# A change to a kernel

A Trainium2 kernel in raw Bass. Each change is traced through the code before it is run; then its result is given, and at the end why.

## The inputs

From the reference program:

~~~python
D_MODEL = 1024
BATCH = 1
SEQ = 1024
DEPTH = 1
DEC_BATCH = 1
DEC_SEQ = 512
PAST_LEN = 128
HEAD_DIM = 64
NA_HEADS = 8
WG_HEADS = 8
WG_KV_HEADS = 2
WG_GROUP = WG_HEADS // WG_KV_HEADS
NA_WIDTH = NA_HEADS * HEAD_DIM
WG_WIDTH = WG_HEADS * HEAD_DIM
WG_KV_WIDTH = WG_KV_HEADS * HEAD_DIM
MIX_WIDTH = NA_WIDTH + WG_WIDTH
IN_WIDTH = 3 * NA_WIDTH + WG_WIDTH + 2 * WG_KV_WIDTH
D_FF = -(-8 * D_MODEL // (3 * 256)) * 256
GRID_W = 64
NA_WIN_ROWS = 8
NA_WIN_COLS = 16
N_META = 16
WINDOW = 128
BLOCK = 128
T5_BUCKETS = 32
T5_MAX_DIST = 128
EPS = 1e-6
NEG_INF = -1e30
SPLITS = (NA_WIDTH, 2 * NA_WIDTH, 3 * NA_WIDTH, 3 * NA_WIDTH + WG_WIDTH,
          3 * NA_WIDTH + WG_WIDTH + WG_KV_WIDTH)
kernel_name = "hybrid_na_swa_encoder"
_drawn_inputs = setup_inputs
def setup_inputs(seed: int = 0) -> dict:
    key = jax.random.key(seed)
    ks = jax.random.split(key, 20)
    f32 = jnp.float32
    def nrm(k, shape, scale):
        return jax.random.normal(k, shape, f32) * scale
    def gain(k, shape):
        return 1.0 + 0.02 * jax.random.normal(k, shape, f32)
    return {
        "x_prompt": nrm(ks[0], (BATCH, SEQ, D_MODEL), 1.0),
        "x_sample": nrm(ks[1], (DEC_BATCH, DEC_SEQ, D_MODEL), 1.0),
        "meta_tokens": nrm(ks[2], (N_META, D_MODEL), 1.0),
        "t5_table": nrm(ks[3], (T5_BUCKETS, WG_HEADS), 0.1),
        "norm1_g": gain(ks[4], (DEPTH, D_MODEL)),
        "w_in": nrm(ks[5], (DEPTH, D_MODEL, IN_WIDTH), D_MODEL ** -0.5),
        "qn_a_g": gain(ks[6], (DEPTH, HEAD_DIM)),
        "kn_a_g": gain(ks[7], (DEPTH, HEAD_DIM)),
        "rpb_a": nrm(ks[8], (DEPTH, NA_HEADS, 2 * NA_WIN_ROWS - 1, 2 * NA_WIN_COLS - 1), 0.1),
        "qn_b_g": gain(ks[9], (DEPTH, HEAD_DIM)),
        "kn_b_g": gain(ks[10], (DEPTH, HEAD_DIM)),
        "sink_b": nrm(ks[11], (DEPTH, WG_HEADS), 0.5),
        "outn_a_g": gain(ks[12], (DEPTH, NA_WIDTH)),
        "outn_b_g": gain(ks[13], (DEPTH, WG_WIDTH)),
        "w_out": nrm(ks[14], (DEPTH, MIX_WIDTH, D_MODEL), MIX_WIDTH ** -0.5),
        "norm2_g": gain(ks[15], (DEPTH, D_MODEL)),
        "w_gate": nrm(ks[16], (DEPTH, D_MODEL, D_FF), D_MODEL ** -0.5),
        "w_up": nrm(ks[17], (DEPTH, D_MODEL, D_FF), D_MODEL ** -0.5),
        "w_down": nrm(ks[18], (DEPTH, D_FF, D_MODEL), D_FF ** -0.5),
    }
def setup_inputs(seed=0):
    import zlib
    import numpy as np
    out = dict(_drawn_inputs(seed))
    spreads = {}
    factors = {'qn_a_g': 4.822,
     'kn_a_g': 5.285,
     'qn_b_g': 4.968,
     'kn_b_g': 4.933,
     'sink_b': 8.0,
     'outn_a_g': 15.765,
     'outn_b_g': 15.586,
     'norm2_g': 5.117,
     't5_table': 3.443,
     'rpb_a': 3.094}
    for name, (base, spread) in spreads.items():
        noise = np.random.default_rng([zlib.crc32(name.encode()), seed]).standard_normal(out[name].shape)
        drawn = base * np.exp(spread * noise) if base else spread * noise
        out[name] = __import__('jax').numpy.asarray(drawn.astype(out[name].dtype))
    for name, factor in factors.items():
        out[name] = (out[name] * factor).astype(out[name].dtype)
    return out
~~~

## The kernel

This version passes the check below. Parts that the changes do not touch are left out, as marked.

~~~python
from contextlib import ExitStack
import numpy as np
import concourse.bass as bass
from concourse import mybir
F32 = mybir.dt.float32
F32R = mybir.dt.float32r
ALU = mybir.AluOpType
ACT = mybir.ActivationFunctionType
P = 128
D = 1024
KT = D // P
SEG = 512
NSEG = 3
# ... lines 14 to 23 left out
KEYS = MK + WIN
# ... lines 25 to 45 left out
def hybrid_encoder_layer(nc, x_prompt, x_sample, meta_tokens, t5_table, norm1_g, w_in, qn_a_g, kn_a_g,
# ... lines 47 to 57 left out
        return nc.alloc_sbuf_tensor_at(name, list(shape), dtype, offset=BASE + offset)
# ... lines 59 to 69 left out
    ident = r("ident", [P, P])
    head_mean = r("head_mean", [P, P])
    eps = r("eps", [P, 1])
# ... lines 73 to 77 left out
    ssq = r("ssq", [P, 13])
    rms = r("rms", [P, 13])
    group_rms = [r(f"group_rms{i}", [P, 2]) for i in range(2)]
    small = r.offset
    qm = r("qm", [P, NSEG, KT, SEG])
    qm_at = [small + g * KT * SEG * 4 for g in range(NSEG)]
# ... lines 84 to 115 left out
    s2 = Region(qm_at[2])
    qs = {"prompt": [[s2(f"qs_p{i}{j}", [P, 2 * SEG], F32R) for j in "hl"] for i in range(2)]}
    s2 = Region(v_at + 4 * 640 * 4)
    qs["sample"] = [[s2(f"qs_s{i}{j}", [P, SEG], F32R) for j in "hl"] for i in range(2)]
    bias = [s(f"bias{i}", [P, 3, KEYS]) for i in range(2)]
# ... lines 121 to 127 left out
    bdh, bdl = s("bdh", [P, SEG], F32R), s("bdl", [P, SEG], F32R)
# ... lines 129 to 131 left out
    s = Region(qm_at[2] + KT * SEG * 4)
    woh, wol = s("woh", [P, KT, D], F32R), s("wol", [P, KT, D], F32R)
    woraw = [s(f"woraw{i}", [P, D]) for i in range(2)]
# ... lines 135 to 140 stand in the diff
    y_at -= y_at % 32
# ... lines 142 to 154 stand in the diff
    line_a_dram = nc.dram_tensor("line_a_dram", [6, NA, LEN_A], F32, kind="Internal").ap()
    line_b_dram = nc.dram_tensor("line_b_dram", [3, NA, LEN_B], F32, kind="Internal").ap()
    table_a = nc.dram_tensor("table_a", [2, 3, NA, P, WIN], F32, kind="Internal").ap()
    table_b = nc.dram_tensor("table_b", [3, NA, P, KEYS], F32, kind="Internal").ap()
    with ExitStack() as ctx:
        bank = [ctx.enter_context(nc.psum_tensor(f"bank{i}", [P, 512], F32)) for i in range(8)]
        def sem(name):
            return ctx.enter_context(nc.semaphore(name))
# ... lines 163 to 192 left out
        root_done = sem("root_done")
# ... lines 194 to 196 left out
        k_lo = sem("k_lo")
        v_turned = sem("v_turned")
        v_hi = sem("v_hi")
        v_lo = sem("v_lo")
# ... lines 201 to 236 left out
        y_in = sem("y_in")
        ms_hi = sem("ms_hi")
        ms_lo = sem("ms_lo")
        mix_mm = sem("mix_mm")
        mix_add = sem("mix_add")
# ... lines 242 to 253 stand in the diff
        gate_hi = sem("gate_hi")
        gate_lo = sem("gate_lo")
# ... lines 256 to 259 left out
        gate_mm = sem("gate_mm")
# ... lines 261 to 268 left out
        def wait(eng, s, v):
            if not isinstance(v, int) or v > 0:
                eng.wait_ge(s, v)
        def waits_apart(eng, *waits):
            for s, v in waits:
                wait(eng, s, v)
            eng.sem_inc(passed[eng.engine], 1)
        def phase_end(eng, k):
            eng.drain().then_inc(phase_done, 1)
            eng.wait_ge(phase_done, 5 * k)
# ... lines 279 to 281 left out
            return pe.matmul(out, lhs[1], rhs[0], start=False, stop=stop, skip_group_check=True)
        def f32(ap):
# ... lines 284 to 290 stand in the diff
            first = 0 if g == 0 else 5 + 4 * (g - 1)
            src = x_of["sample"] if g == 2 else x_of["prompt"]
            t0 = 0 if g == 2 else g * SEG
            tiles = [(first + i, P, i * P, src[t0 + i * P:t0 + (i + 1) * P, :]) for i in range(4)]
            if g == 0:
                tiles.append((first + 4, META, SEG, meta_tokens[:, :]))
            return tiles
        def pairs(eng, body):
# ... lines 299 to 305 stand in the diff
            if kind == "q":
                return i * P + (0 if slot == 0 else 1536)
            if kind == "kv":
                return i * P + (512 if slot == 0 else 1024)
            return 2048 if slot == 0 else 2176
        def normed_number(g, kind, slot, i):
            return 13 * g + (2 * i + slot if kind == "q" else i + 8 if kind == "kv" else 12)
        def v_number(g, kind, i):
            return 5 * g + (i if kind == "kv" else 4)
        def units(g, kind, slot):
            u = [(0, SEG, bank[slot], bank[4 + slot])]
            if g == 0 and kind != "q":
                u.append((SEG, META, bank[2 + slot], bank[5]))
            return u
        def v_turns(g, kind):
            v = raw[1]
            if kind == "kvb" or g == 2:
                return [(v[:, t * P:(t + 1) * P], P, bank[6], t * P) for t in range(4)]
            return [(v[:, t * 64:(t + 1) * 64], 64, bank[6 + t // 4], (t % 4) * P) for t in range(8)]
# ... lines 325 to 445 left out
        def steps(eng, at_, step):
            def body(p, before):
                for hh in range(2):
                    for t in range(at_.nt):
                        step(p, hh, t, True, hh == 1 or before)
# ... lines 451 to 463 left out
        def mix_tile(i, slot):
            flat = qm[:, :, :, :].rearrange("p g k c -> p g (k c)")
            seg = flat[:, bass.ds(i // 2, 1), :].rearrange("p o (k c) -> p (o k) c", k=KT)
            return seg[:, :, bass.ds((i % 2) * 2 * P + slot * P, P)]
# ... lines 468 to 474 left out
        def _(sp):
            def norm_first(g):
                for m, rows, _, src in norm_tiles(g)[:3]:
                    sp.dma_start(xt[g][m % 3][0:rows, :], src).then_inc(x_in[m % 3], 16)
                sp.dma_start(g1[g][:, :], norm1_g.broadcast_to((P, D))).then_inc(g_in, 16)
# ... lines 480 to 500 left out
            with nc.allow_non_contiguous_dma("bias rows of 31 and per-head gains"):
                norm_first(0)
                first_weights(0)
                sp.dma_start(ident[:, :], c_ident).then_inc(const_in, 16)
# ... lines 505 to 509 left out
                sp.dma_start(sink[:, :], sink_b.broadcast_to((P, NA))).then_inc(const_in, 16)
# ... lines 511 to 549 left out
            def attention_loads(a):
# ... lines 551 to 576 left out
                phase_end(sp, END_OF[f"att{a}"])
            first_weights(1)
            norm_rest(1)
            phase_end(sp, END_OF["norm1"])
            weight_loads(1)
            phase_end(sp, END_OF["proj1"])
# ... lines 583 to 587 left out
            phase_end(sp, END_OF["norm2"])
            weight_loads(2)
            phase_end(sp, END_OF["proj2"])
            for a in (2, 3):
                attention_loads(a)
# ... lines 593 to 603 stand in the diff
                for dst, src, s_in, s_free in ((graw, gate_cols[:, :, bass.ds(f * P, P)], gate_in, gate_lo),
                                               (uraw, up_cols[:, :, bass.ds(f * P, P)], up_in, up_lo)):
                    if not first:
# ... lines 607 to 610 left out
                sp.dma_start(draw[:, :, :].rearrange("p k c -> p (k c)"),
                             w_down[0, bass.ds(f * P, P), :]).then_inc(down_in, 16)
            ffn_loads(0, True)
            with sp.Fori(1, NF) as f:
# ... lines 615 to 621 left out
        def _(pool):
            pool.memset(line_a[:, :], 0.0).then_inc(line_zero, 1)
            def project(g):
                def weight_lo(it):
                    for slot in range(2):
                        pool.wait_ge(w_hi, 18 * g + it * 2 + slot + 1)
                        pool.tensor_tensor(wl[slot][:, :, :], wraw[slot][:, :, :], f32(wh[slot][:, :, :]),
                                           ALU.subtract).then_inc(w_lo, 1)
                def body(it, kind, i):
                    if kind != "kvb":
                        weight_lo(it + 1)
# ... lines 633 to 636 left out
            def attention(a):
# ... lines 638 to 647 left out
                def masks(p, hh):
# ... lines 649 to 653 left out
                    for k in range(3):
                        b_, r_, m_ = (x.rearrange(order, k=3, c=A.cols) for x, order in (
# ... lines 656 to 693 left out
                phase_end(pool, END_OF[f"att{a}"])
# ... lines 695 to 701 left out
            for k in range(1, KT, 2):
                pool.wait_ge(wo_lo, k)
                pool.wait_ge(wo_hi, k + 1)
                pool.tensor_tensor(wol[:, k, :], woraw[k % 2][:, :], f32(woh[:, k, :]), ALU.subtract
                                   ).then_inc(wo_lo, 1)
            with pool.Fori(0, 6) as i:
                for slot in range(2):
                    waits_apart(pool, (ms_hi, i * 2 + slot + 1))
# ... lines 710 to 716 stand in the diff
                    pool.wait_ge(s_hi, f + 1)
                    pool.tensor_tensor(lo[:, :, :], rw[:, :, :], f32(hi[:, :, :]), ALU.subtract).then_inc(s_lo, 1)
            with pool.Fori(0, NF) as f:
                ffn(f, False)
        @blk.scalar
        def _(act):
            def lay_out_a(q):
                R, W = GEO["prompt" if q == 0 else "sample"]
                for c in range(W):
                    src = line_a_dram[3 * q, 0:1, PAD_A + (R - 1) * 3 * W - c:][0]
                    src = bass.AP(src.tensor, src.offset, [[LEN_A, 3 * NA], [-3 * W, R], [1, WIN]])
                    dst = table_a[q].rearrange("k h (r c) j -> (k h) r c j", c=W)[:, :, c, :]
                    act.dma_start(dst, src).then_inc(table_a_out[q], 16)
            def lay_out_b():
                for k0, n, off in ((0, MK, P - 1), (MK, WIN, LEN_BM + P - 1)):
                    src = line_b_dram[0, 0:1, off:][0]
                    src = bass.AP(src.tensor, src.offset, [[LEN_B, 3 * NA], [-1, P], [1, n]])
                    dst = table_b[:, :, :, k0:k0 + n].rearrange("k h p c -> (k h) p c")
                    act.dma_start(dst, src).then_inc(table_b_out, 16)
            def norm(g):
# ... lines 737 to 743 left out
                for k, (m, rows, c0, _) in enumerate(tiles):
                    act.wait_ge(x_in[m % 3], 16 * (m // 3 + 1))
                    act.activation(junk1[0:rows, :], xt[g][m % 3][0:rows, :], ACT.Square,
                                   accum_out=ssq[0:rows, m:m + 1]).then_inc(ss_done, 1)
                    act.wait_ge(ss_done, m + 1)
                    act.activation(rms[0:rows, m:m + 1], ssq[0:rows, m:m + 1], ACT.Sqrt, bias=eps[0:rows, :],
                                   scale=1.0 / D).then_inc(rms_done, 1)
# ... lines 751 to 756 left out
            def weight_hi(g, it, slot, free):
# ... lines 758 to 760 left out
                act.activation(wh[slot][:, :, :], wraw[slot][:, :, :], ACT.Copy).then_inc(w_hi, 1)
            def project(g):
                sq, rt = sq_of[g // 2], rt_of[g // 2]
                def body(it, kind, i):
                    normed_slots = (0, 1) if kind == "q" else (0,)
                    j0 = normed_number(g, kind, 0, i)
                    for slot in range(2):
# ... lines 768 to 772 left out
                        wait(act, normed, j0 - 1 if kind == "q" and slot == 0 and not isinstance(i, int) else j0)
                        if slot in normed_slots:
                            for u0, w, b, _ in us:
                                act.activation(raw[slot][:, u0:u0 + w], b[:, 0:w], ACT.Copy)
# ... lines 777 to 783 stand in the diff
                                src = src.rearrange("p (r t c) -> p t r c", r=8, c=W)
                                dst = dst.rearrange("p (t r c) -> p t r c", r=8, c=W)
                            op = act.activation(dst, src, ACT.Copy)
                            if g == 0:
                                src = us[1][2][:, 0:META].rearrange("p (o c) -> p o c", o=1)
                                op = act.activation(vtm[:, :].rearrange("p (o c) -> p o c", o=8),
                                                    src.broadcast_to((P, 8, META)), ACT.Copy)
                            op.then_inc(v_copied, 1)
# ... lines 792 to 798 stand in the diff
                    if kind != "q":
                        act.wait_ge(v_turned, v_number(g, kind, i) + 1)
                        for src, hi, _ in v_dests(g, kind, i):
                            op = act.activation(hi, src, ACT.Copy)
                        if g == 0:
                            c = 4 * P if kind == "kvb" else i * P
                            op = act.activation(vmh[:, bass.ds(c, P)], bank[5][:, 0:P], ACT.Copy)
                        op.then_inc(v_hi, 1)
                        act.wait_ge(normed, j0 + 1)
                        for x, hi, _, _ in k_parts(g, kind, i):
                            op = act.activation(hi, x, ACT.Copy)
                        op.then_inc(k_hi, 1)
                    if isinstance(it, int) and it == 0 and g < 2:
                        with nc.allow_non_contiguous_dma("runs of bias lines"):
# ... lines 813 to 819 left out
            def attention(a):
# ... lines 821 to 834 left out
                def step(p, hh, t, now, before):
# ... lines 836 to 842 left out
                    if b:
# ... lines 844 to 849 left out
                        wait(act, pv_done, m - b[2] + last_block - ago * nt + 1)
# ... lines 851 to 854 left out
                    if b:
                        m = A.tile(*b)
                        waits_apart(act, (inv_done, m + 1))
                        if b[2] == 0:
                            wait(act, m_turned, A.head(b[0], b[1]) - 1)
# ... lines 860 to 862 left out
                    if t == 2 and before:
# ... lines 864 to 866 left out
                        act.activation(pmh[0:rows, :], bank[2][0:rows, WIN:WIN + P], ACT.Copy).then_inc(m_hi, 1)
# ... lines 868 to 873 left out
                    if now and t == 3:
                        h = A.tile(p, hh, 0)
                        waits_apart(act, (pv_done, h if A.seq == "prompt" else h - nt))
                        act.activation(A.v_stage(hh)[0], A.v_of(p, hh)[0], ACT.Copy).then_inc(v_staged, 1)
# ... lines 878 to 894 left out
            for k in range(KT):
                act.wait_ge(wo_in[k % 2], 16 * (k // 2 + 1))
                act.activation(woraw[k % 2][:, :], woraw[k % 2][:, :], ACT.Copy,
                               scale=out_gain[:, k:k + 1]).then_inc(wo_scaled, 1)
                act.wait_ge(wo_scaled, k + 1)
                act.activation(woh[:, k, :], woraw[k % 2][:, :], ACT.Copy).then_inc(wo_hi, 1)
            def mix_hi(i, slot, first=False):
                if not first:
                    act.wait_ge(mix_mm, (i - 1) * 4 + slot * 2 + 2)
                act.activation(msh[slot][:, :, :], mix_tile(i, slot), ACT.Copy).then_inc(ms_hi, 1)
                if not first or slot:
                    waits_apart(act, (o_sum, i * 2 + slot))
                act.activation(osq[:, :, :], mix_tile(i, slot), ACT.Square).then_inc(o_sq, 1)
                act.wait_ge(o_ss, i * 2 + slot + 1)
                if not first:
                    act.wait_ge(mix_add, (i - 1) * 4 + slot * 2 + 2)
                act.activation(group_rms[slot][:, :], bank[6][:, 0:2], ACT.Sqrt, bias=eps[:, :], scale=2.0 / D
# ... lines 912 to 922 stand in the diff
                mix_hi(1, slot)
                mix_ss(0, slot, slot == 0)
            with act.Fori(2, 6) as i:
# ... lines 926 to 950 stand in the diff
                    act.wait_ge(gate_mm, f * 3 + u + 1)
                    if not first:
                        act.wait_ge(act_lo, (f - 1) * 3 + u + 1)
                    act.activation(act_f[:, u * SEG:(u + 1) * SEG], bank[u][:, :], ACT.Silu
                                   ).then_inc(silu_done, 1)
                if not last:
                    split_hi(graw, gh, gate_in, gate_mm, f * 3 + 3, f + 1, gate_hi)
                split_hi(draw, dh, down_in, down_mm, None if first else f * 24, f, down_hi)
                for u in range(3):
# ... lines 960 to 962 left out
                    act.activation(acth[:, u * SEG:(u + 1) * SEG], act_f[:, u * SEG:(u + 1) * SEG], ACT.Copy
                                   ).then_inc(act_hi, 1)
            ffn(0, True, False)
            with act.Fori(1, NF - 1) as f:
# ... lines 967 to 969 left out
        def _(dve):
            dve.memset(eps[:, :], EPS).then_inc(eps_ready, 1)
# ... lines 972 to 982 left out
            def norm(g):
                tiles = norm_tiles(g)
                dve.wait_ge(g_in, 16 * (g + 1))
                def evac(m, rows, c0):
                    for b in range(2):
# ... lines 988 to 990 left out
                        dve.tensor_tensor(htl[sl], src, f32(hth[sl]), ALU.subtract).then_inc(turned_lo, 1)
                for k, (m, rows, c0, _) in enumerate(tiles):
                    dve.wait_ge(rms_done, m + 1)
                    dve.reciprocal(rms[0:rows, m:m + 1], rms[0:rows, m:m + 1]).then_inc(rinv_done, 1)
                    dve.wait_ge(rinv_done, m + 1)
                    x = xt[g][m % 3][0:rows, :]
                    dve.scalar_tensor_tensor(out=x, in0=x, scalar=rms[0:rows, m:m + 1], in1=g1[g][0:rows, :],
                                             op0=ALU.mult, op1=ALU.mult).then_inc(xn_done, 1)
# ... lines 999 to 1004 left out
            def project(g):
                sq, rt = sq_of[g // 2], rt_of[g // 2]
                def body(it, kind, i):
                    for slot in (0, 1) if kind == "q" else (0,):
                        j = normed_number(g, kind, slot, i)
                        us = units(g, kind, slot)
                        dve.wait_ge(root_done, j + 1)
                        for u0, w, _, _ in us:
                            op = dve.reciprocal(rt[slot][:, u0:u0 + w], rt[slot][:, u0:u0 + w])
                        op.then_inc(recip_done, 1)
                        dve.wait_ge(recip_done, j + 1)
                        for u0, w, _, _ in us:
                            if kind == "q":
                                out = qm[:, g, bass.ds(i + 4 * slot, 1), :].rearrange("p o c -> p (o c)")
                                gain = gains[:, 2 * slot:2 * slot + 1]
                            else:
                                out = rt[slot][:, u0:u0 + w]
                                gain = gains[:, 1:2] if kind == "kv" else gains[:, 3:4]
                            op = dve.scalar_tensor_tensor(out=out, in0=raw[slot][:, u0:u0 + w], scalar=gain,
                                                          in1=rt[slot][:, u0:u0 + w], op0=ALU.mult, op1=ALU.mult)
                        op.then_inc(normed, 1)
                    if kind != "q":
                        dve.wait_ge(v_hi, v_number(g, kind, i) + 1)
                        for src, hi, lo in v_dests(g, kind, i):
                            op = dve.tensor_tensor(lo, src, f32(hi), ALU.subtract)
                        if g == 0:
                            c = 4 * P if kind == "kvb" else i * P
                            op = dve.tensor_tensor(vml[:, bass.ds(c, P)], bank[5][:, 0:P],
                                                   f32(vmh[:, bass.ds(c, P)]), ALU.subtract)
                        op.then_inc(v_lo, 1)
                        dve.wait_ge(k_hi, v_number(g, kind, i) + 1)
                        for x, _, lo, native in k_parts(g, kind, i):
                            op = dve.tensor_tensor(lo, x, f32(native), ALU.subtract)
                        op.then_inc(k_lo, 1)
                pairs(dve, body)
                phase_end(dve, END_OF[f"proj{g}"])
            def attention(a):
# ... lines 1042 to 1053 left out
                def biases(p, hh):
                    if A.group == "B":
# ... lines 1056 to 1058 left out
                        dve.memset(bias[hh][:, :, META + 1:MK], MASKED).then_inc(bias_full, 1)
# ... lines 1060 to 1069 left out
                def step(p, hh, t, now, before):
# ... lines 1071 to 1089 left out
                    if t == 3 and before:
                        rows = META * nt
                        dve.wait_ge(m_hi, A.head(*head_before(p, hh)) + 1)
                        dve.tensor_tensor(pml[0:rows, :], bank[2][0:rows, WIN:WIN + P], f32(pmh[0:rows, :]),
                                          ALU.subtract).then_inc(m_lo, 1)
                    b = back(A, p, hh, t, 3, now, before)
                    if b:
                        dve.wait_ge(p_hi, A.tile(*b) + 1)
                        hi, lo = A.pt_out(b[1], b[2])
                        dve.tensor_tensor(lo, bank[2 + b[2] % 2][:, 0:WIN].rearrange("p (k c) -> p k c", c=P),
                                          f32(hi), ALU.subtract).then_inc(p_lo, 1)
                    if now and hh == 1 and t == 3:
                        double_q(p + 1, 0)
                    if hh == 0 and t == 0 and before:
                        double_q(p, 1)
                steps(dve, A, step)
                phase_end(dve, END_OF[f"att{a}"])
# ... lines 1107 to 1114 left out
                attention(a)
            for k in range(0, KT, 2):
                wait(dve, wo_lo, k)
# ... lines 1118 to 1125 stand in the diff
                                      mybir.AxisListType.X, ALU.add).then_inc(o_sum, 1)
# ... lines 1127 to 1132 stand in the diff
                        yt = yt.rearrange("p o c -> p (o c)")
                        for group in range(2):
                            if group:
                                dve.wait_ge(mix_part, i * 4 + slot * 2 + half + 1)
                            op = dve.scalar_tensor_tensor(
# ... lines 1138 to 1171 stand in the diff
                        dve.wait_ge(down_mm, f * 24 + 2 * t + half + 1)
                        yt = y[:, t, half * 512:half * 512 + 512]
                        dve.tensor_tensor(yt, down_bank(t, half)[:, :], yt, ALU.add).then_inc(y_add, 1)
            def ffn(f, first):
                if not first:
                    add_down(f - 1)
                for u in range(3):
                    dve.wait_ge(up_mm, f * 3 + u + 1)
                    dve.wait_ge(silu_done, f * 3 + u + 1)
                    a_ = act_f[:, u * SEG:(u + 1) * SEG]
                    dve.tensor_tensor(a_, UP_BANKS[u][:, :], a_, ALU.mult).then_inc(act_done, 1)
                for u in range(3):
                    dve.wait_ge(act_hi, f * 3 + u + 1)
                    c = slice(u * SEG, (u + 1) * SEG)
                    dve.tensor_tensor(actl[:, c], act_f[:, c], f32(acth[:, c]), ALU.subtract).then_inc(act_lo, 1)
            ffn(0, True)
            with dve.Fori(1, NF) as f:
# ... lines 1189 to 1191 left out
        def _(pe):
# ... lines 1193 to 1199 left out
            def norm(g):
                for m, rows, _, _ in norm_tiles(g):
                    pe.wait_ge(xn_done, m + 1)
                    for b in range(2):
                        wait(pe, turned_lo, 2 * (m - 2) + b + 1)
                        for k in range(4):
                            c = (4 * b + k) * P
                            op = pe.transpose(bank[2 * (m % 2) + b][:, k * rows:(k + 1) * rows],
                                              xt[g][m % 3][0:rows, c:c + P], ident[0:rows, 0:rows])
# ... lines 1209 to 1211 left out
                phase_end(pe, END_OF[f"norm{g}"])
            def project(g):
                sq, rt = sq_of[g // 2], rt_of[g // 2]
                def products(it, kind, i, slot):
                    pe.wait_ge(w_lo, 18 * g + it * 2 + slot + 1)
                    for u0, w, b, _ in units(g, kind, slot):
                        for k in range(KT):
                            rhs = (hth[:, k, u0:u0 + w], htl[:, k, u0:u0 + w])
                            op = product(pe, b[:, 0:w], (wh[slot][:, k, :], wl[slot][:, k, :]), rhs,
                                         k == 0, k == KT - 1)
                    op.then_inc(mm_done, 1)
                def after(kind, i, slot, first=False):
                    if kind == "q" or slot == 0:
# ... lines 1225 to 1234 stand in the diff
                        op.then_inc(mean_done, 1)
                    else:
                        v = v_number(g, kind, i)
                        waits_apart(pe, (v_copied, v + 1), (v_lo, v))
                        for src, rows, b, c0 in v_turns(g, kind):
                            op = pe.transpose(b[0:rows, c0:c0 + P], src, ident[:, :])
                        if g == 0:
                            pe.wait_ge(root_done, normed_number(g, kind, 0, i) + 1)
                            op = pe.transpose(bank[5][:, 0:P], vtm[:, :], ident[:, :])
                        op.then_inc(v_turned, 1)
                def pair(it, kind, i, before, first=False):
                    products(it, kind, i, 0)
                    if before:
                        after(*before, 1)
# ... lines 1249 to 1251 left out
                with pe.Fori(1, 4) as i:
# ... lines 1253 to 1259 left out
            def attention(a):
# ... lines 1261 to 1263 left out
                def scores(p, hh, t):
# ... lines 1265 to 1268 left out
                    wait(pe, maxed, n - 1)
# ... lines 1270 to 1278 left out
                def step(p, hh, t, now, before):
# ... lines 1280 to 1286 left out
                    if b:
                        m = A.tile(*b)
                        pe.wait_ge(scaled, m + 1)
                        wait(pe, p_lo, m - 1)
# ... lines 1291 to 1304 left out
                    if b:
                        blocks = [x for x in range(nt) if A.tiles_of_block(x)[-1] == b[2]]
                        v = A.v_stage(b[1])
                        for x in blocks:
                            pe.wait_ge(p_lo, A.tile(*b) + 1)
                            if x == 0:
                                pe.wait_ge(v_staged, A.head(b[0], b[1]) + 1)
                                pe.wait_ge(v_staged_lo, A.head(b[0], b[1]) + 1)
                                wait(pe, o_out, A.head(b[0], b[1]) - 1)
# ... lines 1314 to 1317 left out
                    if t == A.add_meta and before:
# ... lines 1319 to 1321 left out
                        for x in range(nt):
                            bd = [y_[0:rows, x * HD:(x + 1) * HD] for y_ in (bdh, bdl)]
                            o = bank[4 + 2 * hp[1] + x // 4][0:HD, (x % 4) * P:(x % 4 + 1) * P]
# ... lines 1325 to 1327 left out
                phase_end(pe, END_OF[f"att{a}"])
# ... lines 1329 to 1332 left out
                attention(a)
            norm(2)
# ... lines 1335 to 1342 stand in the diff
                        if not (first and slot == 0):
                            pe.wait_ge(mix_add, i * 4 + slot * 2 + half - 1)
                        for k in range(KT):
                            if first and slot == 0 and half == 0:
                                pe.wait_ge(wo_lo, k + 1)
                            op = product(pe, bank[2 * half + k // 4][:, :],
                                         (msh[slot][:, k, :], msl[slot][:, k, :]),
                                         (woh[:, k, c], wol[:, k, c]), k % 4 == 0, k % 4 == 3)
                        op.then_inc(mix_mm, 1)
                        if half == 0:
                            pe.wait_ge(o_sum, i * 2 + slot + 1)
                            if not (first and slot == 0):
                                pe.wait_ge(o_root, i * 2 + slot)
                            for group in range(2):
                                op = pe.matmul(bank[6][:, group:group + 1], osum[slot][:, group, :],
# ... lines 1358 to 1382 stand in the diff
                    if not first:
# ... lines 1384 to 1393 stand in the diff
                pe.wait_ge(act_lo, f * 3 + 3)
                for t in range(12):
# ... lines 1396 to 1403 left out
            def ffn(f, first, second):
                gate_or_up(f, first, (gh, gl), bank[0:3], gate_lo, gate_mm, silu_done)
# ... lines 1406 to 1410 left out
            with pe.Fori(2, NF) as f:
                ffn(f, False, False)
            down(NF - 1, False)
def shape_constants():
    ident = np.eye(P, dtype=np.float32)
# ... lines 1416 to 1457 left out
        args.append(nc.dram_tensor(name, a.shape, mybir.dt.from_np(a.dtype), kind="ExternalInput").ap())
# ... lines 1459 to 1463 left out
~~~

## The check

Each version is built for the chip and then run in the instruction-level simulator with its race detector on. The run must end, and the outputs must be finite and agree with the reference within bounds. A version can fail by a data race, a semaphore race, a deadlock, NaN or inf, wrong values, a read of memory that it has not written, or a refusal by the build. The simulator fills memory that was never written with NaN and refuses most reads of bytes that still belong to an earlier tile.

## Change 1, to the kernel above

~~~diff
--- before.py
+++ after.py
@@ -135,6 +135,8 @@
     msh = [s(f"msh{i}", [P, KT, P], F32R) for i in range(2)]
     msl = [s(f"msl{i}", [P, KT, P], F32R) for i in range(2)]
     junk2 = s("junk2", [P, D])
+    xn = [s(f"xn{i}", [P, D]) for i in range(2)]
+    g2 = s("g2", [P, D])
     osq = s("osq", [P, KT, P])
     osum = [s(f"osum{i}", [P, 2, P]) for i in range(2)]
     y_at = END - BASE - 12 * D * 4
@@ -142,13 +144,12 @@
     assert s.offset <= y_at
     y = at("y", [P, 12, D], F32, y_at)
     s = Region(small)
-    h2h, h2l = s("h2h", [P, KT, NSEG * SEG], F32R), s("h2l", [P, KT, NSEG * SEG], F32R)
-    ffn_at = s.offset
+    assert s.offset == qm_at[0]
+    h2h, h2l = s("h2h", [P, NSEG, KT, SEG], F32R), s("h2l", [P, NSEG, KT, SEG], F32R)
     graw, uraw, draw = (s(n, [P, KT, P]) for n in ("graw", "uraw", "draw"))
     gh, gl, uh, ul, dh, dl = (s(n, [P, KT, P], F32R) for n in ("gh", "gl", "uh", "ul", "dh", "dl"))
     s2 = Region(s.offset)
-    xn = [s2(f"xn{i}", [P, D]) for i in range(2)]
-    g2 = s2("g2", [P, D])
+    h2t = s2("h2t", [P, KT, SEG], F32R)
     act_f = s("act_f", [P, NSEG * SEG])
     acth, actl = s("acth", [P, NSEG * SEG], F32R), s("actl", [P, NSEG * SEG], F32R)
     assert s.offset <= y_at
@@ -242,12 +243,14 @@
         mix_part = sem("mix_part")
         y_ss = sem("y_ss")
         y_root = sem("y_root")
+        h2_t = sem("h2_t")
+        h2_lo = sem("h2_lo")
+        h2_hi = sem("h2_hi")
+        turned2_out = sem("turned2_out")
         y_inv = sem("y_inv")
         g2_in = sem("g2_in")
         xn2_done = sem("xn2_done")
         turned2 = sem("turned2")
-        turned2_hi = sem("turned2_hi")
-        turned2_lo = sem("turned2_lo")
         gate_in = sem("gate_in")
         up_in = sem("up_in")
         down_in = sem("down_in")
@@ -284,7 +287,7 @@
             return ap.bitcast(F32)
         END_OF = {}
         order = ["norm0", "proj0", "norm1", "proj1", "att0", "att1",
-                 "norm2", "proj2", "att2", "att3", "mix", "mnorm"]
+                 "norm2", "proj2", "att2", "att3", "mix"]
         for i, name in enumerate(order):
             END_OF[name] = i + 1
         def norm_tiles(g):
@@ -299,7 +302,8 @@
             body(0, "q", 0)
             with eng.Fori(1, 4) as i:
                 body(i, "q", i)
-            with eng.Fori(0, 4) as i:
+            body(4, "kv", 0)
+            with eng.Fori(1, 4) as i:
                 body(i + 4, "kv", i)
             body(8, "kvb", 0)
         def columns(kind, slot, i):
@@ -593,11 +597,10 @@
             for k in range(KT):
                 wait(sp, wo_lo, k - 1)
                 sp.dma_start(woraw[k % 2][:, :], w_out[0, k * P:(k + 1) * P, :]).then_inc(wo_in[k % 2], 16)
+            sp.dma_start(g2[:, :], norm2_g.broadcast_to((P, D))).then_inc(g2_in, 16)
             sp.dma_start(y[:, 0:8, :], x_of["prompt"].rearrange("(t p) d -> p t d", p=P)).then_inc(y_in, 16)
             sp.dma_start(y[:, 8:12, :], x_of["sample"].rearrange("(t p) d -> p t d", p=P)).then_inc(y_in, 16)
             phase_end(sp, END_OF["mix"])
-            sp.dma_start(g2[:, :], norm2_g.broadcast_to((P, D))).then_inc(g2_in, 16)
-            phase_end(sp, END_OF["mnorm"])
             gate_cols = w_gate[0].rearrange("(k p) c -> p k c", p=P)
             up_cols = w_up[0].rearrange("(k p) c -> p k c", p=P)
             def ffn_loads(f, first):
@@ -710,7 +713,6 @@
                     pool.tensor_tensor(msl[slot][:, :, :], mix_tile(i, slot), f32(msh[slot][:, :, :]),
                                        ALU.subtract).then_inc(ms_lo, 1)
             phase_end(pool, END_OF["mix"])
-            phase_end(pool, END_OF["mnorm"])
             def ffn(f, first):
                 for rw, hi, lo, s_hi, s_lo in ((graw, gh, gl, gate_hi, gate_lo), (uraw, uh, ul, up_hi, up_lo),
                                                (draw, dh, dl, down_hi, down_lo)):
@@ -777,7 +779,7 @@
                                 op = act.activation(sq[slot][:, u0:u0 + w], b[:, 0:w], ACT.Square)
                             op.then_inc(squared, 1)
                         else:
-                            act.wait_ge(v_turned, v_number(g, kind, i))
+                            wait(act, v_turned, v_number(g, kind, i))
                             src, dst = us[0][2][:, 0:SEG], raw[1][:, 0:SEG]
                             if kind == "kv":
                                 W = 16 if g == 2 else 8
@@ -792,7 +794,7 @@
                     for slot in normed_slots:
                         act.wait_ge(mean_done, j0 + slot + 1)
                         if kind != "q":
-                            act.wait_ge(k_lo, v_number(g, kind, i))
+                            wait(act, k_lo, v_number(g, kind, i))
                         for u0, w, _, mb in units(g, kind, slot):
                             op = act.activation(rt[slot][:, u0:u0 + w], mb[:, 0:w], ACT.Sqrt, bias=eps[:, :])
                         op.then_inc(root_done, 1)
@@ -912,11 +914,20 @@
                                ).then_inc(o_root, 1)
             def mix_ss(i, slot, first=False):
                 tile_ = i * 2 + slot
+                act.wait_ge(mix_add, i * 4 + slot * 2 + 2)
                 if not first:
-                    act.wait_ge(y_ss, tile_)
-                act.wait_ge(mix_add, i * 4 + slot * 2 + 2)
+                    act.wait_ge(y_root, tile_)
                 act.activation(junk2[:, :], y[:, bass.ds(tile_, 1), :].rearrange("p o c -> p (o c)"), ACT.Square,
                                accum_out=ssq[:, bass.ds(tile_, 1)]).then_inc(y_ss, 1)
+                act.wait_ge(y_ss, tile_ + 1)
+                act.activation(rms[:, bass.ds(tile_, 1)], ssq[:, bass.ds(tile_, 1)], ACT.Sqrt, bias=eps[:, :],
+                               scale=1.0 / D).then_inc(y_root, 1)
+            def mix_out(i, slot):
+                for b in range(2):
+                    act.wait_ge(turned2, i * 4 + slot * 2 + b + 1)
+                    act.activation(mix_tile(i, slot)[:, 4 * b:4 * b + 4, :],
+                                   bank[4 + b][:, :].rearrange("p (k c) -> p k c", c=P), ACT.Copy
+                                   ).then_inc(turned2_out, 1)
             for slot in range(2):
                 mix_hi(0, slot, True)
             for slot in range(2):
@@ -926,25 +937,26 @@
                 for slot in range(2):
                     mix_hi(i, slot)
                     mix_ss(i - 1, slot)
+                    mix_out(i - 2, slot)
             for slot in range(2):
                 mix_ss(5, slot)
-            act.wait_ge(y_ss, 12)
-            act.activation(rms[:, 0:12], ssq[:, 0:12], ACT.Sqrt, bias=eps[:, :], scale=1.0 / D).then_inc(y_root, 1)
+                mix_out(4, slot)
+            for slot in range(2):
+                mix_out(5, slot)
             phase_end(act, END_OF["mix"])
-            with act.Fori(0, 6) as i:
-                for slot in range(2):
-                    for b in range(2):
-                        act.wait_ge(turned2, i * 4 + slot * 2 + b + 1)
-                        src = bank[2 * slot + b][:, :].rearrange("p (k c) -> p k c", c=P)
-                        act.activation(h2h[:, 4 * b:4 * b + 4, bass.ds(i * 2 * P + slot * P, P)], src, ACT.Copy
-                                       ).then_inc(turned2_hi, 1)
-            phase_end(act, END_OF["mnorm"])
             def split_hi(rw, hi, s_in, s_mm, used, f, s_hi):
                 act.wait_ge(s_in, (f + 1) * 16)
                 if used is not None:
                     act.wait_ge(s_mm, used)
                 act.activation(hi[:, :, :], rw[:, :, :], ACT.Copy).then_inc(s_hi, 1)
-            split_hi(graw, gh, gate_in, gate_mm, None, 0, gate_hi)
+            for g in range(NSEG):
+                for k in range(KT):
+                    if g:
+                        act.wait_ge(h2_hi, KT * (g - 1) + k + 1)
+                    act.activation(h2t[:, k, :], qm[:, g, k, :], ACT.Copy).then_inc(h2_t, 1)
+                if g == 0:
+                    split_hi(graw, gh, gate_in, gate_mm, None, 0, gate_hi)
+            act.wait_ge(h2_hi, NSEG * KT)
             def ffn(f, first, last):
                 split_hi(uraw, uh, up_in, up_mm, None if first else f * 3, f, up_hi)
                 for u in range(3):
@@ -1118,8 +1130,18 @@
                 dve.wait_ge(wo_hi, k + 1)
                 dve.tensor_tensor(wol[:, k, :], woraw[k % 2][:, :], f32(woh[:, k, :]), ALU.subtract
                                   ).then_inc(wo_lo, 1)
-            dve.wait_ge(y_in, 32)
-            with dve.Fori(0, 6) as i:
+            def normed2(i, slot, first):
+                tile_ = i * 2 + slot
+                dve.wait_ge(y_root, tile_ + 1)
+                r_ = rms[:, bass.ds(tile_, 1)]
+                dve.reciprocal(r_, r_).then_inc(y_inv, 1)
+                dve.wait_ge(y_inv, tile_ + 1)
+                if not first:
+                    dve.wait_ge(turned2, tile_ * 2 - 2)
+                dve.scalar_tensor_tensor(out=xn[slot][:, :],
+                                         in0=y[:, bass.ds(tile_, 1), :].rearrange("p o c -> p (o c)"),
+                                         scalar=r_, in1=g2[:, :], op0=ALU.mult, op1=ALU.mult).then_inc(xn2_done, 1)
+            def mixed(i, before):
                 for slot in range(2):
                     dve.wait_ge(o_sq, i * 2 + slot + 1)
                     dve.tensor_reduce(osum[slot][:, :, :], osq[:, :, :].rearrange("p (g k) c -> p g c k", g=2),
@@ -1127,6 +1149,9 @@
                     dve.wait_ge(o_root, i * 2 + slot + 1)
                     dve.reciprocal(group_rms[slot][:, :], group_rms[slot][:, :]).then_inc(o_inv, 1)
                     dve.wait_ge(o_inv, i * 2 + slot + 1)
+                    if before is None and slot == 0:
+                        dve.wait_ge(y_in, 32)
+                        dve.wait_ge(g2_in, 16)
                     for half in range(2):
                         dve.wait_ge(mix_mm, i * 4 + slot * 2 + half + 1)
                         yt = y[:, bass.ds(i * 2 + slot, 1), half * 512:half * 512 + 512]
@@ -1138,34 +1163,21 @@
                                 out=yt, in0=bank[2 * half + group][:, :],
                                 scalar=group_rms[slot][:, group:group + 1], in1=yt, op0=ALU.mult, op1=ALU.add)
                             op.then_inc(mix_add if group else mix_part, 1)
-            dve.wait_ge(y_root, 1)
-            dve.reciprocal(rms[:, 0:12], rms[:, 0:12]).then_inc(y_inv, 1)
+                    if before is not None:
+                        normed2(before, slot, isinstance(before, int))
+            mixed(0, None)
+            mixed(1, 0)
+            with dve.Fori(2, 6) as i:
+                mixed(i, i - 1)
+            for slot in range(2):
+                normed2(5, slot, False)
             phase_end(dve, END_OF["mix"])
-            dve.wait_ge(g2_in, 16)
-            def evac2(i, slot):
-                for b in range(2):
-                    dve.wait_ge(turned2_hi, i * 4 + slot * 2 + b + 1)
-                    src = bank[2 * slot + b][:, :].rearrange("p (k c) -> p k c", c=P)
-                    c = bass.ds(i * 2 * P + slot * P, P)
-                    dve.tensor_tensor(h2l[:, 4 * b:4 * b + 4, c], src, f32(h2h[:, 4 * b:4 * b + 4, c]),
-                                      ALU.subtract).then_inc(turned2_lo, 1)
-            def normed2(i, slot, first):
-                if not first:
-                    dve.wait_ge(turned2, (i - 1) * 4 + slot * 2 + 2)
-                tile_ = i * 2 + slot
-                dve.scalar_tensor_tensor(out=xn[slot][:, :],
-                                         in0=y[:, bass.ds(tile_, 1), :].rearrange("p o c -> p (o c)"),
-                                         scalar=rms[:, bass.ds(tile_, 1)], in1=g2[:, :],
-                                         op0=ALU.mult, op1=ALU.mult).then_inc(xn2_done, 1)
-            for slot in range(2):
-                normed2(0, slot, True)
-            with dve.Fori(1, 6) as i:
-                for slot in range(2):
-                    evac2(i - 1, slot)
-                    normed2(i, slot, False)
-            for slot in range(2):
-                evac2(5, slot)
-            phase_end(dve, END_OF["mnorm"])
+            for g in range(NSEG):
+                for k in range(KT):
+                    dve.wait_ge(h2_t, KT * g + k + 1)
+                    dve.tensor_tensor(h2l[:, g, k, :], qm[:, g, k, :], f32(h2t[:, k, :]), ALU.subtract).then_inc(h2_lo, 1)
+                    dve.wait_ge(h2_lo, KT * g + k + 1)
+                    dve.tensor_copy(h2h[:, g, k, :], h2t[:, k, :]).then_inc(h2_hi, 1)
             def add_down(f):
                 for t in range(12):
                     for half in range(2):
@@ -1225,10 +1237,10 @@
                         j = normed_number(g, kind, slot, i)
                         pe.wait_ge(squared, j + 1)
                         if not (first and g == 0):
-                            pe.wait_ge(root_done, j - 1 if kind == "q" and not first else
+                            wait(pe, root_done, j - 1 if kind == "q" and not first else
                                        normed_number(g, kind, 0, i))
                         if g == 0 and kind != "q":
-                            pe.wait_ge(v_lo, v_number(g, kind, i))
+                            wait(pe, v_lo, v_number(g, kind, i))
                         for u0, w, _, mb in units(g, kind, slot):
                             op = pe.matmul(mb[:, 0:w], head_mean[:, :], sq[slot][:, u0:u0 + w],
                                            start=True, stop=True)
@@ -1335,8 +1347,10 @@
             project(2)
             for a in (2, 3):
                 attention(a)
-            def mix(i, first):
+            def mix(i, first, before):
                 for slot in range(2):
+                    if before is not None:
+                        turn2(before, slot, isinstance(before, int) and slot == 0)
                     pe.wait_ge(ms_lo, i * 2 + slot + 1)
                     for half in range(2):
                         c = slice(half * 512, half * 512 + 512)
@@ -1358,25 +1372,25 @@
                                                ones[:, 0:1], start=(group == 0), stop=True,
                                                skip_group_check=True)
                             op.then_inc(o_ss, 1)
-            mix(0, True)
-            with pe.Fori(1, 6) as i:
-                mix(i, False)
+            def turn2(i, slot, first=False):
+                pe.wait_ge(xn2_done, i * 2 + slot + 1)
+                for b in range(2):
+                    if not first:
+                        pe.wait_ge(turned2_out, i * 4 + slot * 2 + b - 1)
+                    for k in range(4):
+                        c = (4 * b + k) * P
+                        op = pe.transpose(bank[4 + b][:, k * P:(k + 1) * P], xn[slot][:, c:c + P], ident[:, :])
+                    op.then_inc(turned2, 1)
+            mix(0, True, None)
+            mix(1, False, None)
+            mix(2, False, 0)
+            with pe.Fori(3, 6) as i:
+                mix(i, False, i - 2)
+            for slot in range(2):
+                turn2(4, slot)
+            for slot in range(2):
+                turn2(5, slot)
             phase_end(pe, END_OF["mix"])
-            def turn2(i, first):
-                for slot in range(2):
-                    pe.wait_ge(xn2_done, i * 2 + slot + 1)
-                    for b in range(2):
-                        if not first:
-                            pe.wait_ge(turned2_lo, (i - 1) * 4 + slot * 2 + b + 1)
-                        for k in range(4):
-                            c = (4 * b + k) * P
-                            op = pe.transpose(bank[2 * slot + b][:, k * P:(k + 1) * P], xn[slot][:, c:c + P],
-                                              ident[:, :])
-                        op.then_inc(turned2, 1)
-            turn2(0, True)
-            with pe.Fori(1, 6) as i:
-                turn2(i, False)
-            phase_end(pe, END_OF["mnorm"])
             def gate_or_up(f, first, w, b0, s_lo, s_mm, s_read):
                 pe.wait_ge(s_lo, f + 1)
                 for u in range(3):
@@ -1384,10 +1398,11 @@
                         pe.wait_ge(s_read, (f - 1) * 3 + u + 1)
                     if s_mm is up_mm and u and not first:
                         pe.wait_ge(y_add, f * 24 - 6 + u + 2)
-                    c = slice(u * SEG, (u + 1) * SEG)
                     for k in range(KT):
+                        if first and s_mm is gate_mm:
+                            pe.wait_ge(h2_hi, u * KT + k + 1)
                         op = product(pe, b0[u][:, :], (w[0][:, k, :], w[1][:, k, :]),
-                                     (h2h[:, k, c], h2l[:, k, c]), k == 0, k == KT - 1)
+                                     (h2h[:, u, k, :], h2l[:, u, k, :]), k == 0, k == KT - 1)
                     op.then_inc(s_mm, 1)
             def down(f, first):
                 pe.wait_ge(down_lo, f + 1)
~~~

### Trace

1. Hunks in order.
- `xn`, `g2` move to the mix region behind `junk2`.
- `h2h`, `h2l` become [P, NSEG, KT, SEG] from `qm_at[0]`; `h2t` [P, KT, SEG] F32R is new, at the offset where `act_f` starts.
- New semaphores `h2_t`, `h2_lo`, `h2_hi`, `turned2_out`; `turned2_hi`, `turned2_lo` go.
- Phase "mnorm" is removed.
- `pairs` peels the first "kv" trip.
- SP: the `g2` load moves into the mix phase.
- POOL: loses the "mnorm" barrier.
- ACT project: two `wait_ge` become `wait`.
- ACT mix: Sqrt per tile (`y_root`); `mix_out` copies banks 4, 5 into `qm`; after the barrier `qm` is copied to `h2t`.
- DVE: `normed2` runs inside `mixed`; after the barrier it writes `h2l`, then `h2h`.
- PE project: two `wait_ge` become `wait`.
- PE: `turn2` runs inside `mix` on banks 4, 5; the first gate waits on `h2_hi`.

2. Barrier count. SP, POOL, ACT, DVE and PE each lose one `phase_end(..., END_OF["mnorm"])`. "mix" stays 11, target 55, five engines.

3. Peeled "kv" trip. For g=0, `v_number` is now the integer 0, and `wait` skips it at all four converted sites. `act.wait_ge(normed, j0 + 1)` gives 9. `0 < ` holds for the other raw waits, such as `v_number + 1` = 1. `isinstance(it, int) and it == 0` is false for it=4. PE keeps its own loops (lines 1249 to 1251 and 1253 to 1259 left out). Increment totals are unchanged.

4. Space. Mix region: `qm` ends at small+48K. `woh`, `wol` 64K, `woraw` 8K, `msh`, `msl` 16K, `junk2` 4K, `osq` 4K, `osum` 2K, 98K before; plus 12K new, ending at small+158K. FFN region: 96K + 12K + 24K = small+132K; `act_f`, `acth`, `actl` end at 150K, `h2t` (16K) at 148K. The passing asserts give only y_at ≥ small+150K. With 48K for `y` and about 208K usable, 158K leaves roughly 2K for what precedes `small`, and `ident` and `head_mean` take 1K. BASE, END and lines 59 to 69 and 73 to 77 are left out, so the byte total cannot be formed. `assert s.offset <= y_at` stays an open risk.

5. Mix phase, deadlock? Tile T = 2i+slot. ACT order: hi0, hi1, hi2, ss0, hi3, ss1, hi4, ss2, out0, hi5, ss3, out1. DVE: mixed0, 1, 2, normed0, mixed3, normed1. PE: mix0..3, turn0, mix4, turn1, mix5.
- turn(T) needs normed(T), which follows mixed(T+2), which needs mix(T+2); PE issued that earlier.
- turn(T) waits `turned2_out` ≥ 2T+b−1, out(T−1), which follows hi(T+3) and ss(T+1) on ACT. hi(T+3) needs `o_ss` T+4 from mix(T+3), issued before turn(T).
- mix(T+4) needs `ms_lo`, from the first copy of hi(T+4), which follows out(T−1), and that needs only turn(T−1).
- Tail: ACT ss10, out8, ss11, out9, out10, out11; DVE normed10, 11 wait `turned2` 18 and 20, that is turn8 and turn9, which need normed8, normed9, out7, out8. No cycle appears.

6. Banks 4, 5. Mix products use banks 0 to 3, group sums bank 6. For T=1, b=0 the wait is 1, out(0, b=0) of bank 4; b=1 waits 2, bank 5. ACT reads after `turned2` ≥ 2T+b+1. PE and ACT alternate per bank.

7. `xn[slot]` reuse. normed(T) waits `turned2` ≥ 2T−2, both halves of turn(T−2), same slot; T=2 gives 2. `first` covers T=0, 1 only. The Trainium skill, PSUM page, states that matmuls complete in program order, so the increment on the last transpose covers all four. `g2` is read after `g2_in` 16.

8. `mix_out` overwrites tile T of `qm`. Who read it? ACT's copy and Square, POOL's `msl`. turn(T) follows mix(T) on PE, which waited `ms_lo` T+1 and `o_sum` T+1 (behind `o_sq`). `turned2` carries this to ACT. Other tiles occupy other columns: T=5 is segment 1, columns 128 to 255.

9. `ssq`, `rms`, `junk2`. ss(T) waits `y_root` T, behind `y_ss` T, so the `junk2` rewrite is ordered. Sqrt waits `y_ss` T+1; reciprocal waits `y_root` T+1; the product waits `y_inv` T+1. Columns 0 to 11 lie within 13.

10. Split after the barrier. `h2h` [g, k] covers exactly `qm` [g, k]: offset g·16K + k·2K. ACT reads `qm[g,k]`, then DVE waits `h2_t` 8g+k+1, reads it, waits `h2_lo`, and overwrites it. Each `qm` chunk is read under its name before `h2h` replaces it. `h2t[k]` is rewritten for g=1 after `h2_hi` ≥ k+1, for g=2, k=7 after 16. `h2l` (48K to 96K) and `h2t` overlay mix buffers, closed by the barrier. PE waits `h2_hi` up to 24 in the first gate; the up products follow on PE. The copy is F32R to F32R in SBUF and moves already rounded values; the Trainium skill does not say whether the builder restricts it.

11. `act_f`, `acth`, `actl` overlay `h2t` (`act_f` k=0..2, `acth` k=3..5, `actl` k=6, 7). `act.wait_ge(h2_hi, NSEG * KT)` precedes every ACT write; `actl` on DVE waits `act_hi`, behind that wait.

12. Removed ACT loop and the `rw` reads. `split_hi` of `graw` waits `gate_in` 16, issued by SP after the barrier. POOL waits `gate_hi`. `add_down` touches `y` after the barrier that ends normed11.

13. `mix_part` and `mix_add` in-place updates of `yt`: `y_in` 32 is now waited inside mixed(0), slot 0, before the first read. ss(T) waits `mix_add` 2T+2; normed(T) is behind it through `y_root`.

14. Banks 0 to 3 reuse. `pe.wait_ge(mix_add, i*4 + slot*2 + half - 1)` is unchanged. Removing `turn2` from these banks takes away no wait that the products need; the gate writes banks 0 to 2 after the barrier.

15. Semaphore waits. `h2_t`, `h2_lo`, `h2_hi`, `turned2`, `turned2_out`, `y_root`, `y_inv` each have one incrementing engine. `g2_in` has one DMA, waited at 16; `y_in` is waited at its full 32.

16. Values. Hi is now a rounding of the F32 copy of the PSUM data, lo the difference; same numbers as before. Token order: u=g, column (T%4)·128, matching `y` tile T.

17. Weighing. No printed line shows a race, a cycle or a wrong index. The open risks are the 12K growth against `y_at` (step 4), then name aliasing of `h2h` over `qm`. The riskiest new access is `dve.tensor_copy(h2h[:, g, k, :], h2t[:, k, :])` over live `qm` bytes, closed by `dve.wait_ge(h2_lo, KT * g + k + 1)` together with the `h2_t` wait. The forecast is a pass, with a build refusal on space as the main alternative.

Verdict before the run: it passes the check (chance of passing: 66 in 100).

### Result

The version passed the check.

## Why change 1 passed

A near version read memory that it had not written, or went out of bounds:

~~~text
RuntimeError: Attempt to read data for sbuf tensor h2h_146 (id: 103) accessed memory that's potentially conflicting with
  - qm_61 (line 58, 
~~~

From that version to this one:

~~~diff
--- before.py
+++ after.py
@@ -954,5 +954,5 @@
                     if g:
                         act.wait_ge(h2_hi, KT * (g - 1) + k + 1)
-                    act.activation(h2t[:, k, :], f32(h2h[:, g, k, :]), ACT.Copy).then_inc(h2_t, 1)
+                    act.activation(h2t[:, k, :], qm[:, g, k, :], ACT.Copy).then_inc(h2_t, 1)
                 if g == 0:
                     split_hi(graw, gh, gate_in, gate_mm, None, 0, gate_hi)
@@ -1176,8 +1176,7 @@
                 for k in range(KT):
                     dve.wait_ge(h2_t, KT * g + k + 1)
-                    x = h2h[:, g, k, :]
-                    dve.tensor_tensor(h2l[:, g, k, :], f32(x), f32(h2t[:, k, :]), ALU.subtract).then_inc(h2_lo, 1)
+                    dve.tensor_tensor(h2l[:, g, k, :], qm[:, g, k, :], f32(h2t[:, k, :]), ALU.subtract).then_inc(h2_lo, 1)
                     dve.wait_ge(h2_lo, KT * g + k + 1)
-                    dve.tensor_copy(x, h2t[:, k, :]).then_inc(h2_hi, 1)
+                    dve.tensor_copy(h2h[:, g, k, :], h2t[:, k, :]).then_inc(h2_hi, 1)
             def add_down(f):
                 for t in range(12):
~~~

The weakest place is the split after the "mix" barrier, where `h2h` starts at `qm_at[0]` and covers exactly the bytes of `qm`, 3·8·512·4 = 48 KiB per partition. `mix_out` writes the transposed tiles through `mix_tile`, a view of `qm`. The deciding rule is the simulator's, stated in the check and shown by the message: most reads are refused while the bytes still belong to another tensor. It is not a skill-page rule.

The passing version reads under the writer's name, in `act.activation(h2t[:, k, :], qm[:, g, k, :], ACT.Copy)` and in the subtraction into `h2l`. The first access under `h2h` is then a write, `dve.tensor_copy(h2h[:, g, k, :], h2t[:, k, :])`, placed behind the `h2_t` and `h2_lo` waits. PE reads each chunk after `h2_hi` reaches `u * KT + k + 1`, at most 24.

The near version read `f32(h2h[:, g, k, :])` on ACT and `f32(x)` on DVE before anything was written as `h2h`. The message names `h2h_146` against `qm_61`. It gives no instruction; the ACT copy is likely first, since DVE waits on `h2_t`. Both versions address the same bytes under the same waits, so a chip would likely read the same values (not run).

The trace in hindsight. The forecast was right. Step 10 decided it: each `qm` chunk is read under its own name before `h2h` replaces it.

Step 5 is false in "`o_ss` T+4 from mix(T+3), issued before turn(T)" for T=9, 10 and 11: tiles end at 11, so mix(12) and later do not exist; its mixed(T+2) likewise does not exist for T=10 and 11. The tail line gives the order there. Step 12 omits that SP's first loads into `graw`, at small+96K, overlay `wol` (small+80K to 112K); the barrier orders them.

Step 3 is false in "`wait` skips it at all four converted sites": only three of them wait on `v_number`; PE's `root_done` site waits on `normed_number`, 8 for the first "kv" trip of g=0, and is not skipped. Step 3 also rested on left-out PE loops, step 4 on the left-out BASE and END. The pass settles both step 17 doubts for the build and simulator: the 12K growth fits under `y_at`, and the aliasing of `h2h` over `qm` is accepted. It also settles step 10's doubt about the F32R copy.

To carry over. When a change lays a new SBUF tensor over the bytes of a live one, list for each chunk the name of its last writer and check that every read uses that name until the new name has been written, with a wait between the last old read and that write.
